# A change to a kernel

A Trainium2 kernel in raw Bass. Each change is traced through the code before it is run; then its result is given, and at the end why.

## The inputs

From the reference program:

~~~python
D_MODEL = 1024
BATCH = 1
SEQ = 256
DEPTH = 2
DEC_BATCH = 8
DEC_SEQ = 8
PAST_LEN = 2048
PAGE_SIZE = 128
N_RET_HEADS = 4
RET_DK = D_MODEL // N_RET_HEADS
RET_DV = 2 * RET_DK
RET_QK = N_RET_HEADS * RET_DK
RET_V = N_RET_HEADS * RET_DV
RET_CHUNK = 128
ROPE_BASE = 10000.0
D_CONV = D_MODEL
CONV_WIDTH = 31
D_FF = ((8 * D_MODEL // 3 + 255) // 256) * 256
N_IN = 2 * RET_QK + 2 * RET_V + 2 * D_CONV + 2 * D_MODEL
EPS = 1e-6
kernel_name = "retnet_conformer_gated_hybrid_step"
_drawn_inputs = setup_inputs
def setup_inputs(seed: int = 0) -> dict:
    key = jax.random.key(seed)
    ks = jax.random.split(key, 24)
    f32 = jnp.float32
    def nrm(k, shape, scale):
        return jax.random.normal(k, shape, f32) * scale
    def gain(k, shape):
        return 1.0 + 0.02 * jax.random.normal(k, shape, f32)
    return {
        "x_prompt": nrm(ks[0], (BATCH, SEQ, D_MODEL), 1.0),
        "x_sample": nrm(ks[1], (DEC_BATCH, DEC_SEQ, D_MODEL), 1.0),
        "state_ret": nrm(ks[2], (DEPTH, DEC_BATCH, N_RET_HEADS, RET_DK, RET_DV), 0.5),
        "state_conv": nrm(ks[3], (DEPTH, DEC_BATCH, CONV_WIDTH - 1, D_CONV), 0.5),
        "g_mix_pre": gain(ks[4], (DEPTH, D_MODEL)),
        "g_mix_post": gain(ks[5], (DEPTH, D_MODEL)),
        "g_ffn_pre": gain(ks[6], (DEPTH, D_MODEL)),
        "g_ffn_post": gain(ks[7], (DEPTH, D_MODEL)),
        "w_in": nrm(ks[8], (DEPTH, D_MODEL, N_IN), D_MODEL ** -0.5),
        "b_gate": nrm(ks[9], (DEPTH, 2 * D_MODEL), 0.02),
        "ret_gn_gain": gain(ks[10], (DEPTH, RET_V)),
        "w_ret_out": nrm(ks[11], (DEPTH, RET_V, D_MODEL), RET_V ** -0.5),
        "conv_w": nrm(ks[12], (DEPTH, CONV_WIDTH, D_CONV), CONV_WIDTH ** -0.5),
        "conv_b": nrm(ks[13], (DEPTH, D_CONV), 0.02),
        "conv_ln_g": gain(ks[14], (DEPTH, D_CONV)),
        "conv_ln_b": nrm(ks[15], (DEPTH, D_CONV), 0.02),
        "w_conv_out": nrm(ks[16], (DEPTH, D_CONV, D_MODEL), D_CONV ** -0.5),
        "w_o": nrm(ks[17], (DEPTH, D_MODEL, D_MODEL), D_MODEL ** -0.5),
        "w_ffn_gate": nrm(ks[18], (DEPTH, D_MODEL, D_FF), D_MODEL ** -0.5),
        "w_ffn_up": nrm(ks[19], (DEPTH, D_MODEL, D_FF), D_MODEL ** -0.5),
        "w_ffn_down": nrm(ks[20], (DEPTH, D_FF, D_MODEL), D_FF ** -0.5),
    }
def setup_inputs(seed=0):
    import zlib
    import numpy as np
    out = dict(_drawn_inputs(seed))
    spreads = {}
    factors = {'g_ffn_post': 3.184,
     'b_gate': 5.913,
     'ret_gn_gain': 3.303,
     'conv_ln_g': 2.692,
     'conv_ln_b': 3.048}
    for name, (base, spread) in spreads.items():
        noise = np.random.default_rng([zlib.crc32(name.encode()), seed]).standard_normal(out[name].shape)
        drawn = base * np.exp(spread * noise) if base else spread * noise
        out[name] = __import__('jax').numpy.asarray(drawn.astype(out[name].dtype))
    for name, factor in factors.items():
        out[name] = (out[name] * factor).astype(out[name].dtype)
    return out
~~~

## The kernel

This version passes the check below. Parts that the changes do not touch are left out, as marked.

~~~python
import itertools
import math
from contextlib import ExitStack
import numpy as np
import concourse.bass as bass
from concourse import mybir
F32 = mybir.dt.float32
F32R = mybir.dt.float32r
ALU = mybir.AluOpType
ACT = mybir.ActivationFunctionType
ds = bass.ds
P = 128
D = 1024
DEPTH = 2
SEQ = 256
DB, DS = 8, 8
PAST = 2048
T = SEQ + DB * DS
HEADS = 4
DK, DV = 256, 512
TAPS = 31
# ... lines 22 to 24 left out
KT = D // P
FT = FF // P
VT = HEADS * DV // P
UB = 8
RING = 4
SBUF_END = 229344
AHEAD = 3
U_CIN, U_HEAD, U_GB, U_RET, U_CO, U_WO, U_GU, U_DOWN, UNITS = 0, 16, 64, 72, 96, 104, 112, 156, 180
# ... lines 33 to 36 left out
RSTDS, RS_CONV, RS_POST, RS_FFN, RS_POST2 = 5, 1, 2, 3, 4
# ... lines 38 to 41 left out
FREE_PAIRS, H_TILES = 4, ((0, 1, 2), (3, 4, 5), (6, 7))
# ... lines 43 to 61 left out
    before = []
# ... lines 63 to 67 left out
QUADS, QUAD = 4, 4
# ... lines 69 to 73 left out
C_COS, C_SIN, C_MASK, C_KDEC, C_KS, C_KM, C_VS, C_VM, C_QDEC, C_CD, C_ID = 0, 320, 640, 2432, 2440, 2444, 2448, 2449, 2452, 2708, 2712
# ... lines 75 to 77 left out
G_MIXPRE, G_MIXPOST, G_FFNPRE, G_FFNPOST, G_GATE, G_RET, G_LNG, G_LNB, G_CB, G_CW = 0, 8, 16, 24, 32, 48, 64, 72, 80, 88
NPAR = G_CW + KT * TAPS
def program(nc, w, xin, consts, params, r_in, c_in, x_out, rp_out, rs_out, cp_out, cs_out):
    ctx = ExitStack()
    with ctx:
        def sem(name):
            return ctx.enter_context(nc.semaphore(name))
        at = [-(-nc.sbuf_base // 32) * 32]
        def sb(name, *shape, dtype=F32, offset=None):
            where = at[0] if offset is None else offset
            if offset is None:
                at[0] += -(-4 * math.prod(shape) // 32) * 32
            return nc.alloc_sbuf_tensor_at(name, [P, *shape], dtype, offset=where)
        wring = [sb(f"wring{i}", UB, P) for i in range(RING)]
        whi = [sb(f"whi{i}", UB, P, dtype=F32R) for i in range(RING)]
        wlo = [sb(f"wlo{i}", UB, P, dtype=F32R) for i in range(RING)]
# ... lines 94 to 99 left out
        sig = sb("sig", 4, T)
        tmp_at = at[0]
        tmp = sb("tmp", 4, T)
        con = sb("con", NCONST)
# ... lines 104 to 110 stand in the diff
        rs3, nm3 = sb("rs3", 3), sb("nm3", 3)
        sts = sb("sts", 2, P, dtype=F32R)
        sm = sb("sm", 2 * 4 * DS)
        shs = sb("shs", 2 * 4 * DS, dtype=F32R)
        qkv_at = at[0]
        qkv = sb("qkv", 8, T)
        sgb = sb("sgb", KT, T, offset=qkv_at)
        sq8 = sb("sq8", KT, T, offset=qkv_at)
        go_at = at[0]
        go = sb("go", VT, T)
        zhi = sb("zhi", KT, T, dtype=F32R, offset=go_at)
        zlo = sb("zlo", KT, T, dtype=F32R, offset=go_at + KT * T * 4)
        sqz = sb("sqz", KT, T, offset=go_at + KT * T * 4)
        uhi = sb("uhi", KT, T, dtype=F32R, offset=go_at)
        ulo = sb("ulo", KT, T, dtype=F32R, offset=go_at + KT * T * 4)
# ... lines 126 to 132 stand in the diff
        khs = sb("khs", 2, DK, dtype=F32R)
        vst = sb("vst", 2, DV, dtype=F32R)
        vhs = sb("vhs", 2, DV, dtype=F32R, offset=tmp_at)
        vtok = sb("vtok", 2, DV)
# ... lines 137 to 142 left out
        cw = sb("cw", KT * (1 + TAPS), offset=vdup_at)
# ... lines 144 to 146 left out
        past = sb("past", KT, DB, DS, offset=sg_at)
        ptap = sb("ptap", KT, DB, DS, offset=sg_at + KT * DB * DS * 4)
# ... lines 149 to 159 left out
        bank = [ctx.enter_context(nc.psum_tensor(f"bank{i}", [P, 512], F32)) for i in range(8)]
        aux = bank[4:7]
        X = bank[7]
# ... lines 163 to 166 left out
        lo_done = sem("lo_done")
        unit_done = sem("unit_done")
        aux_done = sem("aux_done")
        stat_done = sem("stat_done")
        sig_done = sem("sig_done")
        v_copied = sem("v_copied")
        sq_done = sem("sq_done")
        sq_paired = sem("sq_paired")
        x_halves = sem("x_halves")
        sq_halves = sem("sq_halves")
        ffn_up = sem("ffn_up")
        stat_read = sem("stat_read")
        rstd_done = sem("rstd_done")
        act_aux = sem("act_aux")
        zsig_done = sem("zsig_done")
# ... lines 182 to 188 stand in the diff
        bn_done, mv_done, ln_done, rs_done, nm_done, o_normed = (sem(n) for n in ("bn_done", "mv_done", "ln_done", "rs_done", "nm_done", "o_normed"))
        conv_sum = sem("conv_sum")
        g_hi, g_ready = sem("g_hi"), sem("g_ready")
        z_hi, z_ready = sem("z_hi"), sem("z_ready")
# ... lines 193 to 202 left out
        conv_norm = sem("conv_norm")
        ret_gated = sem("ret_gated")
        merge_step = sem("merge_step")
# ... lines 206 to 212 stand in the diff
        r_loaded = [sem(f"r_loaded{i}") for i in range(2)]
        r_stored = [sem(f"r_stored{i}") for i in range(2)]
        pst_stored = sem("pst_stored")
# ... lines 216 to 219 left out
            return sg if hd % 2 else sig
        def g_(c):
            return par[:, c:c + 1]
# ... lines 223 to 231 stand in the diff
                    sp.dma_start(wring[s][:, :, :], w[i * RING + s]).then_inc(w_ready[s], 16)
            for s in range(RING):
                sp.wait_ge(w_ready[s], (DEPTH * UNITS // RING + 1) * 16)
            for i, (k, n) in enumerate(MIX_GROUPS):
                sp.wait_ge(post_step, (DEPTH - 1) * POSTS + (POSTS0 + 2 * i + 2))
                sp.dma_start(x_out[:, k:k + n, :], x[:, k:k + n, :]).then_inc(x_stored, 16)
            sp.wait_ge(x_stored, len(MIX_GROUPS) * 16)
        @block.gpsimd
        def _(pool):
# ... lines 241 to 244 left out
            def past_taps(l, past, ptap, bias, weights, paced=False):
                weights = weights.rearrange("p (n k) -> p n k", n=KT)
                for k in range(PAD):
                    n = min(DS, PAD - k)
                    tap = weights[:, :, k:k + 1].rearrange("p n (b t) -> p n b t", b=1).to_broadcast([P, KT, DB, n])
                    if paced:
                        pool.wait_ge(unit_done, (l - 1) * UNITS + (U_GU + FFN_FIRST + k * TAP_UNITS // PAD))
                    if k:
                        pool.wait_ge(sample_conv_step, l * SAMPLE_OPS + 2 * k - 1)
                    pool.tensor_tensor(window(ptap if k else past, 0, n), window(us, k, n), tap, ALU.mult).then_inc(sample_conv_step, 1)
                    if k:
                        pool.wait_ge(sample_conv_step, l * SAMPLE_OPS + 2 * k)
                        pool.tensor_tensor(window(past, 0, n), window(past, 0, n), window(ptap, 0, n), ALU.add).then_inc(sample_conv_step, 1)
                bias = bias.rearrange("p (n b t) -> p n b t", b=1, t=1).to_broadcast([P, KT, DB, DS])
                pool.wait_ge(sample_conv_step, l * SAMPLE_OPS + PAST_OPS - 1)
                pool.tensor_tensor(window(us, 0, DS), past[:, :, :, :], bias, ALU.add).then_inc(sample_conv_step, 1)
            def new_taps(l, hd):
                weights = par[:, G_CW:G_CW + KT * TAPS].rearrange("p (n k) -> p n k", n=KT)
                out = acc[:, :, SEQ:T].rearrange("p n (b t) -> p n b t", b=DB)
                pool.wait_ge(unit_done, l * UNITS + U_HEAD + (hd + 1) * HEAD_UNITS + NEW_TAP_UNIT)
                for i in NEW_TAPS[hd]:
# ... lines 266 to 269 left out
                    pool.tensor_tensor(window(stap, 0, n), window(us, PAD, n), tap, ALU.mult).then_inc(sample_conv_step, 1)
# ... lines 271 to 298 left out
            def conv_pair_sum(l, pair):
# ... lines 300 to 304 left out
                else:
                    pool.wait_ge(sample_conv_step, (l + 1) * SAMPLE_OPS)
                a = acc[:, 0:2, :] if pair == 1 else pairs[:, :, :]
# ... lines 308 to 318 stand in the diff
                if l == 0:
# ... lines 320 to 326 stand in the diff
                pool.dma_start(cs_out[l], us[:, :, :, :]).then_inc(u_saved, 16)
                pool.wait_ge(u_saved, l * 32 + 32)
                for hd in range(HEADS - 1):
# ... lines 330 to 337 left out
                pool.wait_ge(sq_done, l * SQS + (SQ_CONV + KT))
# ... lines 339 to 341 left out
                if l + 1 < DEPTH:
                    pool.wait_ge(m_ready, l * 8 + 8)
                    load_past(l + 1)
                    pool.dma_start(cw[:, :], params[l + 1, :, G_CB:NPAR]).then_inc(cw_loaded, 16)
                    pool.wait_ge(u_loaded, l * 16 + 32)
                    pool.wait_ge(cw_loaded, l * 16 + 16)
                    past_taps(l + 1, past, ptap, cw[:, 0:KT], cw[:, KT:KT * (1 + TAPS)], paced=True)
# ... lines 349 to 355 stand in the diff
        def _(pe):
            def unit(l, q, j, g, rhs, k0=0, n=UB, start=True, stop=True, ready=None, between=None):
                pe.wait_ge(lo_done, l * UNITS + q * RING + (j + 1))
                for k in range(n):
                    if ready is not None:
                        ready(k0 + k)
                    hi, lo = rhs(k0 + k)
                    pe.matmul(bank[g][:, 0:T], whi[j][:, k, :], hi, start=start and k == 0, stop=False)
                    pe.matmul(bank[g][:, 0:T], whi[j][:, k, :], lo, start=False, stop=False)
                    mm = pe.matmul(bank[g][:, 0:T], wlo[j][:, k, :], hi, start=False, stop=stop and k == n - 1)
                    if k == n - 1:
                        mm.then_inc(unit_done, 1)
                    if between is not None:
                        between(k)
            def tile_of(hi, lo):
                return lambda k: (hi[:, k, :], lo[:, k, :])
            h_tile, u_tile = tile_of(hhi, hlo), tile_of(uhi, ulo)
            def first_units(l, q, rhs, hi_ready, ready, between=None):
                pe.wait_ge(lo_done, l * UNITS + (q * RING + AHEAD))
                for k in range(UB):
                    hi, lo = rhs(k)
                    hi_ready(k)
                    for j in range(AHEAD):
                        pe.matmul(bank[j][:, 0:T], whi[j][:, k, :], hi, start=(k == 0), stop=False)
                        pe.matmul(bank[j][:, 0:T], wlo[j][:, k, :], hi, start=False, stop=False)
                    ready(k)
                    for j in range(AHEAD):
                        mm = pe.matmul(bank[j][:, 0:T], whi[j][:, k, :], lo, start=False, stop=(k == UB - 1))
                        if k == UB - 1:
# ... lines 385 to 390 stand in the diff
            def square_mean(l, sq0, k):
                pe.wait_ge(sq_done, l * SQS + (sq0 + k + 1))
                return pe.matmul(X[:, 0:T], ones_d[:, :], sq8[:, k, :], start=False, stop=(k == KT - 1))
            def paired_square_mean(l, sub, i):
                pe.wait_ge(sq_paired, l * 6 + (3 * sub + i + 1))
                pe.matmul(X[:, 0:T], ones_d[:, :], sq8[:, 2 * i + 1, :], start=(i == 0), stop=False)
# ... lines 397 to 401 left out
            def stat(l, i, src, n, ones, sq=None, out=X):
                for k in range(n):
                    if sq is not None:
                        sq(k)
                    mm = pe.matmul(out[:, 0:T], ones[:, :], src(k), start=(k == 0), stop=(k == n - 1))
# ... lines 407 to 422 left out
            def early(l, hd, j, first=False):
                H = l * HEADS + hd
                ident = con[:, C_ID:C_ID + P]
                def value_rows(c):
                    for e in range(4):
                        mm = pe.transpose(aux[(A_V + c) % 3][:, e * P:(e + 1) * P], qkv[:, 4 + e, c * P:(c + 1) * P], ident)
                    mm.then_inc(aux_done, 1)
                if j == 8:
# ... lines 431 to 433 left out
                    for c in range(2):
                        for d in range(2):
                            mm = pe.transpose(aux[0][:, c * DK + d * P:c * DK + (d + 1) * P], qkv[:, 2 + d, c * P:(c + 1) * P], ident)
                    mm.then_inc(aux_done, 1)
                    pe.wait_ge(dup_ready, H * 6 + 2)
                    for g in range(2):
                        for d in range(2):
                            mm = pe.transpose(aux[1][:, g * DK + d * P:g * DK + (d + 1) * P], kdup[:, d, g, :], ident)
                    mm.then_inc(aux_done, 1)
                if j == 9:
# ... lines 444 to 449 left out
                    for g in range(2):
                        for d in range(2):
                            mm = pe.matmul(b[:, SEQ + P + 32 * g:SEQ + P + 32 * (g + 1)], kdup[:, d, g, :],
# ... lines 453 to 459 left out
                if j == 11:
                    pe.wait_ge(dup_ready, H * 6 + 6)
                    for g in range(2):
                        aux_free(H, A_VS + g)
                        for e in range(4):
                            mm = pe.transpose(aux[(A_VS + g) % 3][:, e * P:(e + 1) * P], vdup[:, e, g, :], ident)
                        mm.then_inc(aux_done, 1)
            def late_out(l, hd, p):
# ... lines 468 to 473 left out
                mm = pe.matmul(o[:, :], stm[:, p * P:(p + 1) * P], vtok[:, 0, :], start=True, stop=(p == 0))
                if p == 1:
                    mm = pe.matmul(o[:, :], stm[:, SEQ:SEQ + P], vtok[:, 1, :], start=False, stop=True)
# ... lines 477 to 483 left out
            def late_query(l, hd, q):
                pe.wait_ge(r_loaded[q % 2], (l * HEADS + hd) * 32 + (q // 2 + 1) * 16)
                for i in range(QUAD):
                    mm = pe.matmul(X[32 * i:32 * i + 2 * DS, :], qz[:, q % 2, q // 2 * QUAD + i, :], state[q % 2][:, i, :],
# ... lines 488 to 513 left out
            def late_prompt_state(l, hd, d):
# ... lines 515 to 517 left out
                for c in range(2):
                    mm = pe.matmul(ring(pos)[:, :], kdec[:, c, d * P:(d + 1) * P], vtok[:, c, :],
                                   start=(c == 0), stop=(c == 1))
                mm.then_inc(aux_done, 1)
# ... lines 522 to 537 left out
            def head(l, hd, first):
                H = l * HEADS + hd
                for j in range(HEAD_UNITS):
# ... lines 541 to 553 left out
                    unit(l, hd * 3 + (U_HEAD // RING + j // RING), j % RING, j % 4, h_tile,
                         between=None if first else lambda k: late(l, hd - 1, j, k))
                    early(l, hd, j, first)
            def h_read(l, k):
# ... lines 558 to 573 stand in the diff
                    return mm
                def x_both(k):
                    if k == 5:
                        x_half(0)
                    if k == 6:
                        x_half(1).then_inc(stat_done, 1)
# ... lines 580 to 603 stand in the diff
                    head(l, hd, False)
                for n in range(KT):
                    if n < 4:
                        pe.wait_ge(sg_ready, l * 16 + (13 + n))
# ... lines 608 to 612 left out
                    unit(l, u // RING, u % RING, n % 4, h_tile, between=lambda k: late(l, HEADS - 1, n, k))
                for n in range(KT):
# ... lines 615 to 621 left out
                    if n == 2:
                        pe.wait_ge(conv_sum, l * 7 + 4)
                        pe.matmul(X[:, 0:T], ones_d[:, :], pairs[:, 0, :], start=True, stop=True).then_inc(stat_done, 1)
# ... lines 625 to 632 left out
                    if n == 4:
                        pe.wait_ge(stat_read, l * STATS + (ST_CMEAN + 1))
                        pe.wait_ge(conv_sum, l * 7 + 7)
                        pe.matmul(X[:, 0:T], ones_d[:, :], sqz[:, 0, :], start=True, stop=True).then_inc(stat_done, 1)
# ... lines 637 to 648 left out
                for n in range(KT):
# ... lines 650 to 654 left out
                    unit(l, u // RING, u % RING, n % 4, h_tile,
                         ready=(lambda k: pe.wait_ge(m_ready, l * 8 + (k + 1))) if n == 0 else None,
                         between=lambda k: square_means(l, 0, SQ_POST, n, k))
                square_mean(l, SQ_POST, KT - 1).then_inc(stat_done, 1)
                keep_clock(12)
                def half_mean(i):
# ... lines 661 to 663 left out
                    for k in (4 * i, 4 * i + 1):
                        mm = pe.matmul(X[:, 0:T], ones_d[:, :], sq8[:, k, :], start=(k == 0), stop=(k == 5))
# ... lines 666 to 678 left out
                for n in range(KT):
# ... lines 680 to 683 left out
                    for p in range(3):
                        u = U_DOWN + 3 * n + p
                        unit(l, u // RING, u % RING, n % 4, tile_of(fhi, flo), k0=8 * p, n=min(8, FT - 8 * p),
                             start=(p == 0), stop=(p == 2),
                             ready=(lambda k: pe.wait_ge(f_ready, l * FT + (k + 1))) if n == 0 else None,
                             between=(lambda k: square_means(l, 1, SQ_POST2, n, k)) if p == 0 else None)
# ... lines 690 to 693 left out
        def _(act):
            def split(l, u):
                v = u + AHEAD
                s = v % RING
                act.wait_ge(w_ready[s], l * (UNITS // RING * 16) + (v // RING + 1) * 16)
                if v >= RING:
                    act.wait_ge(unit_done, l * UNITS + (v + 1 - RING))
                act.activation(whi[s][:, :, :], wring[s][:, :, :], ACT.Copy).then_inc(hi_done, 1)
            def gemm(l, u):
                act.wait_ge(unit_done, l * UNITS + (u + 1))
            def log_exp_table():
                act.preload_act_table_set("natural_log_exp_and_others")
# ... lines 706 to 756 left out
            def head(l, hd, first):
                H = l * HEADS + hd
                for j in range(HEAD_UNITS):
# ... lines 760 to 762 left out
                    if 4 <= j < 8:
# ... lines 764 to 766 left out
                        act.activation(qkv[:, j, :], bank[j % 4][:, 0:T], ACT.Copy).then_inc(v_copied, 1)
                    if j == 8:
                        act.wait_ge(rope_step, H * ROPES + ROPES)
                        act.wait_ge(v_copied, H * 4 + 4)
                        for t0, n, buf in ((2, 2, kdup), (4, 4, vdup)):
                            for i in range(n):
                                src = qkv[:, t0 + i, SEQ:T].rearrange("p (b o t) -> p b o t", b=DB, o=1).to_broadcast([P, DB, 4, DS])
                                act.activation(buf[:, i, :, :].rearrange("p g (b o t) -> p (g b) o t", b=4, o=4), src,
                                               ACT.Copy).then_inc(dup_ready, 1)
                    if j == 9:
                        act.wait_ge(aux_done, H * AUX_HEAD + (A_KTS + 1))
                        act.activation(khs[:, :, :], aux[1][:, :].rearrange("p (g d) -> p g d", g=2), ACT.Copy,
                                       scale=con[:, ds(hd + C_KS, 1)]).then_inc(k_signed, 1)
                    if j == 10:
                        act.wait_ge(sample_masked, H + 1)
                        act.activation(shs[:, :], sm[:, :], ACT.Copy, scale=col(C_SS, 1)).then_inc(score_signed, 1)
                    if j >= 8:
                        if first:
                            act.wait_ge(u_ready, l * 16 + (2 * (j - 4) + 2))
                        act.wait_ge(unit_done, l * UNITS + hd * HEAD_UNITS + (U_HEAD + j + 1))
                        act.activation(gates(hd)[:, j - 8, :], bank[j % 4][:, 0:T], ACT.Silu).then_inc(sg_ready, 1)
                    if j == 10:
                        for c in range(2):
                            act.wait_ge(aux_done, H * AUX_HEAD + (A_V + c + 1))
                            act.activation(vtok[:, c, :], aux[(A_V + c) % 3][:, :], ACT.Copy).then_inc(act_aux, 1)
                    if j == 11:
                        for g in range(2):
                            act.wait_ge(aux_done, H * AUX_HEAD + (A_VS + g + 1))
                            act.activation(vhs[:, g, :], aux[(A_VS + g) % 3][:, :], ACT.Copy, scale=col(C_VS, 1)).then_inc(v_signed, 1)
# ... lines 796 to 798 left out
            def squares_of_products(l, u0, ustep, sq0):
                for n in range(KT):
                    for p in range(ustep):
                        split(l, u0 + ustep * n + p)
                    act.wait_ge(unit_done, l * UNITS + (u0 + ustep * n + ustep))
                    act.activation(sq8[:, n, :], bank[n % 4][:, 0:T], ACT.Square).then_inc(sq_done, 1)
            def halves_of_h(l, tiles):
# ... lines 806 to 816 stand in the diff
            def half_of_z(l, k):
                act.wait_ge(conv_norm, l * 24 + (16 + k + 1))
                act.activation(zhi[:, k, :], acc[:, k, :], ACT.Copy).then_inc(z_hi, 1)
# ... lines 820 to 843 stand in the diff
                            act.wait_ge(u_ready, l * 16 + (2 * (n - 4) + 2))
                        gemm(l, U_CIN + 2 * n)
                        sigmoid(sig[:, n % 4, :], bank[(2 * n) % 4][:, 0:T])
                    split(l, U_CIN + 2 * n + 1)
# ... lines 848 to 852 left out
                for n in range(KT):
                    split(l, U_GB + n)
                    late(l, HEADS - 1, n, True)
                    gemm(l, U_GB + n)
                    sigmoid(sgb[:, n, :], bank[n % 4][:, 0:T], bias=g_(G_GATE + 8 + n))
                    if n >= 5:
                        c = n - 5
                        act.wait_ge(dve_aux, l * (HEADS * AUX_DVE) + AUX_DVE * (c + 1))
                        act.activation(ghi[:, 4 * c:4 * c + 4, :], go[:, 4 * c:4 * c + 4, :], ACT.Copy).then_inc(g_hi, 1)
                act.wait_ge(pst_stored, l * (HEADS * 16) + HEADS * 16)
                for j in range(4):
                    act.wait_ge(dve_aux, l * (HEADS * AUX_DVE) + (HEADS * AUX_DVE - 4 + j + 1))
                    act.activation(ghi[:, 12 + j, :], go[:, 12 + j, :], ACT.Copy).then_inc(g_hi, 1)
                for n in range(KT):
# ... lines 867 to 873 left out
                    if n == 2:
                        act.wait_ge(stat_done, l * STATS + (ST_CMEAN + 1))
                        act.activation(cmean[:, :], X[:, 0:T], ACT.Copy).then_inc(stat_read, 1)
                    if n == 3:
                        act.wait_ge(g_ready, l * 7 + 7)
                        for k in range(KT):
                            act.wait_ge(conv_norm, l * 24 + (k + 1))
                            act.activation(sqz[:, k, :], acc[:, k, :], ACT.Square).then_inc(sq_done, 1)
# ... lines 882 to 902 left out
                act.wait_ge(stat_done, l * STATS + (ST_POST + 1))
                rsqrt(l, X[:, 0:T], ST_POST, RS_POST)
                for i, (k0, n) in enumerate(MIX_GROUPS):
                    act.wait_ge(post_step, l * POSTS + (2 * i + 2))
                    for k in range(k0, k0 + n):
                        act.activation(hhi[:, k, :], x[:, k, :], ACT.Copy, scale=g_(G_FFNPRE + k)).then_inc(h_hi, 1)
                    for k in range(k0, k0 + n):
                        act.activation(sq8[:, k, :], x[:, k, :], ACT.Square).then_inc(sq_done, 1)
                act.wait_ge(stat_done, l * STATS + (ST_FFN + 1))
                rsqrt(l, X[:, 0:T], ST_FFN, RS_FFN)
                def f_half(n):
                    act.wait_ge(ffn_step, l * (2 * FT) + (2 * n + 2))
                    act.activation(fhi[:, n, :], tmp[:, n % 4, :], ACT.Copy).then_inc(f_hi, 1)
                split(l, U_GU + 1)
                for n in range(FT):
                    if n:
                        split(l, U_GU + 2 * n)
# ... lines 920 to 923 left out
                    if n:
                        split(l, U_GU + 2 * n + 1)
                f_half(FT - 1)
                log_exp_table()
                squares_of_products(l, U_DOWN, 3, SQ_POST2)
# ... lines 929 to 939 stand in the diff
        def _(dve):
            def lower(dst, value, hi):
                return dve.tensor_tensor(dst, value, hi.bitcast(F32), ALU.subtract)
            def split(l, u, hd=0):
                v = u + AHEAD
                s = v % RING
                if isinstance(hd, int):
                    dve.wait_ge(hi_done, l * UNITS + (v + 1 + hd * HEAD_UNITS))
                else:
                    dve.wait_ge(hi_done, l * UNITS + hd * HEAD_UNITS + (v + 1))
                lower(wlo[s][:, :, :], wring[s][:, :, :], whi[s][:, :, :]).then_inc(lo_done, 1)
            def h_value_of(l, k):
                dve.scalar_tensor_tensor(out=acc[:, k, :], in0=x[:, k, :], scalar=g_(G_MIXPRE + k), in1=rstd[:, :],
                                         op0=ALU.mult, op1=ALU.mult).then_inc(h_value, 1)
# ... lines 954 to 968 stand in the diff
                    tap = g_(G_CW + n * TAPS + k)
                    out, src = acc[:, n, 0:SEQ], up[:, n, k:k + SEQ]
                    if k == 0:
                        dve.tensor_scalar(out, src, tap, g_(G_CB + n), ALU.mult, ALU.add).then_inc(conv_step, 1)
                    else:
                        dve.wait_ge(conv_step, l * (KT * CONVS) + pair * (2 * CONVS) + (2 * (k - 1) + i + 1))
                        dve.scalar_tensor_tensor(out=out, in0=src, scalar=tap, in1=out, op0=ALU.mult, op1=ALU.add).then_inc(conv_step, 1)
            taps_done = [itertools.count() for l in range(DEPTH)]
# ... lines 977 to 979 left out
            def rope(l, hd, i, first):
# ... lines 981 to 983 left out
                dve.wait_ge(unit_done, l * UNITS + hd * HEAD_UNITS + (U_HEAD + 2 * i + 2))
# ... lines 985 to 987 left out
                for n, (a, b) in enumerate(((x1, cos), (x2, sin), (x1, sin), (x2, cos))):
                    dve.tensor_tensor(tmp[:, n, :], a, b, ALU.mult).then_inc(rope_step, 1)
                dve.wait_ge(rope_step, base + 2)
                dve.tensor_tensor(qkv[:, 2 * i, :], tmp[:, 0, :], tmp[:, 1, :], ALU.subtract).then_inc(rope_step, 1)
                dve.wait_ge(rope_step, base + 4)
                dve.tensor_tensor(qkv[:, 2 * i + 1, :], tmp[:, 2, :], tmp[:, 3, :], ALU.add).then_inc(rope_step, 1)
            def update(l, hd, i):
# ... lines 995 to 997 left out
                dve.scalar_tensor_tensor(out=st, in0=st, scalar=con[:, ds(hd + C_CD, 1)], in1=ring(pos)[:, :],
                                         op0=ALU.mult, op1=ALU.add).then_inc(dve_aux, 1)
# ... lines 1000 to 1085 left out
            def stacked_scores(l, hd):
                dve.wait_ge(score_signed, l * HEADS + hd + 1)
                if l or hd:
                    dve.wait_ge(stat_done, (l * HEADS + hd - 1) // HEADS * STATS + ((hd - 1) % HEADS + (ST_X + 1)))
# ... lines 1090 to 1123 left out
            dve.memset(sts[:, :, :].bitcast(F32), 0.0)
            dve.memset(ones_d[:, :], 1.0 / D).then_inc(memset_done, 1)
            dve.memset(eps[:, :], EPS).then_inc(memset_done, 1)
            def x_squares(l, i):
# ... lines 1128 to 1150 stand in the diff
                        if n == FREE_PAIRS - 1:
                            for k in H_TILES[n - 1]:
                                h_low_of(l, k)
                        dve.wait_ge(unit_done, l * UNITS + (U_CIN + 2 * n + 1))
                        dve.tensor_tensor(sig[:, n % 4, :], bank[(2 * n) % 4][:, 0:T], rstd[:, :], ALU.mult).then_inc(cin_step, 1)
                    split(l, U_CIN + 2 * n + 1)
                    dve.wait_ge(unit_done, l * UNITS + (U_CIN + 2 * n + 2))
# ... lines 1158 to 1164 stand in the diff
                    dve.tensor_tensor(us[:, n, :, PAD:PAD + DS], b[:, SEQ:T].rearrange("p (b t) -> p b t", b=DB),
                                      s[:, SEQ:T].rearrange("p (b t) -> p b t", b=DB), ALU.mult).then_inc(u_ready, 1)
                    if free and n < len(H_TILES):
                        for k in H_TILES[n]:
                            h_value_of(l, k)
                        if n:
                            for k in H_TILES[n - 1]:
                                h_low_of(l, k)
# ... lines 1173 to 1176 left out
                dve.wait_ge(con_loaded, 16)
# ... lines 1178 to 1259 left out
                def x_group(l, step, k, n):
                    y = tmp[:, k % 4:k % 4 + n, :]
                    scale = rstd[:, :].rearrange("p (o t) -> p o t", o=1).to_broadcast([P, n, T])
# ... lines 1263 to 1265 left out
                def x_low(k):
                    dve.wait_ge(h_hi, l * 16 + (8 + k + 1))
                    dve.scalar_tensor_tensor(out=hlo[:, k, :], in0=x[:, k, :], scalar=g_(G_FFNPRE + k), in1=hhi[:, k, :].bitcast(F32),
                                             op0=ALU.mult, op1=ALU.subtract).then_inc(h_ready, 1)
                def add_squares(i):
                    dve.wait_ge(sq_done, l * SQS + (SQ_FFN + 4 * i + 4))
# ... lines 1272 to 1285 left out
                dve.wait_ge(rstd_done, l * RSTDS + (RS_FFN + 1))
                for n in range(FT):
                    if n:
                        split(l, U_GU + 2 * n)
                    b = (2 * n) % 4
                    dve.wait_ge(unit_done, l * UNITS + (U_GU + 2 * n + 1))
                    dve.tensor_tensor(sig[:, n % 4, :], bank[b][:, 0:T], rstd[:, :], ALU.mult).then_inc(ffn_step, 1)
                    if n:
                        ffn_low(n - 1)
                        split(l, U_GU + 2 * n + 1)
                    dve.wait_ge(unit_done, l * UNITS + (U_GU + 2 * n + 2))
                    if n >= 4:
                        dve.wait_ge(f_ready, l * FT + (n - 3))
                    dve.tensor_tensor(tmp[:, n % 4, :], bank[b + 1][:, 0:T], rstd[:, :], ALU.mult).then_inc(ffn_up, 1)
                    dve.wait_ge(ffn_up, l * FT + (n + 1))
                    dve.wait_ge(sig_done, l * SIGS + (SIG_GATE + n + 1))
# ... lines 1302 to 1311 stand in the diff
                        continue
                    for low in LOWS[i]:
# ... lines 1314 to 1320 stand in the diff
    c = np.zeros((P, NCONST), np.float32)
    half = DK // 2
    freqs = (np.float32(10000.0) ** (-np.arange(half, dtype=np.float32) / np.float32(half))).astype(np.float32)
    pos = np.concatenate([np.arange(SEQ), np.tile(PAST + np.arange(DS), DB)]).astype(np.float32)
    ang = (pos[None, :] * freqs[:, None]).astype(np.float32).astype(np.float64)
    c[:, C_COS:C_COS + T], c[:, C_SIN:C_SIN + T] = np.cos(ang), np.sin(ang)
    scale = DK ** -0.5
    p = np.arange(P)
    for h in range(HEADS):
        g = float(np.log1p(-np.exp2(-5.0 - h)))
        j, i = p[:, None], np.arange(SEQ)[None, :]
        m = np.where(i >= j, np.exp(g * np.maximum(i - j, 0)), 0.0) * scale
# ... lines 1333 to 1373 left out
def kernel(x_prompt, x_sample, state_ret, state_conv, g_mix_pre, g_mix_post, g_ffn_pre, g_ffn_post, w_in, b_gate,
# ... lines 1375 to 1380 left out
    params = np.concatenate(
# ... lines 1382 to 1410 left out
~~~

## The check

Each version is built for the chip and then run in the instruction-level simulator with its race detector on. The run must end, and the outputs must be finite and agree with the reference within bounds. A version can fail by a data race, a semaphore race, a deadlock, NaN or inf, wrong values, a read of memory that it has not written, or a refusal by the build. The simulator fills memory that was never written with NaN and refuses most reads of bytes that still belong to an earlier tile. The race detector takes semaphore waits and drains, with what follows from them, as order. Queue order serves between TensorE's matmuls and transposes, except in the row-tile case below; on another engine it does not order a compute instruction's write after an earlier compute instruction's read, whatever the distance. It also counts as data races, when nothing orders them, two engines on one PSUM bank and 32-partition quadrant, reads included; two matmuls from different row tiles of one tiling mode into one bank and quadrant; and two Pool instructions in which different Q7 cores both read or both write the same 16 partitions, the cores being counted from each operand's start partition. A wait on an engine's compute instruction covers its earlier compute instructions. Most reads of SBUF or PSUM bytes last written under another tensor's name are refused, padding included.

## Change 1, to the kernel above

~~~diff
--- before.py
+++ after.py
@@ -104,7 +104,7 @@
         par = sb("par", NPAR)
         ones_d = sb("ones_d", P)
         eps = sb("eps", 1)
-        gpre = sb("gpre", KT)
+        gpre = sb("gpre", DEPTH, KT)
         qz = sb("qz", 2, DB, 2 * DS)
         bn = sb("bn", 3, 6)
         mv = sb("mv", 3, 2)
@@ -126,7 +126,6 @@
         up_at = at[0]
         up = sb("up", KT, SEQ + PAD)
         stap = sb("stap", KT, DB, DS, offset=go_at + (HEADS - 1) * 4 * T * 4)
-        past0 = sb("past0", KT, DB, DS, offset=go_at + (HEADS - 1) * 4 * T * 4 + KT * DB * DS * 4)
         head_at = at[0]
         kdec = sb("kdec", 2, DK)
         kst = sb("kst", 2, DK, dtype=F32R)
@@ -182,7 +181,7 @@
         dve_aux = sem("dve_aux")
         memset_done = sem("memset_done")
         pad_zeroed = sem("pad_zeroed")
-        gpre_loaded = sem("gpre_loaded")
+        gpre_loaded = [sem(f"gpre_loaded{l}") for l in range(DEPTH)]
         ux_hi, ux_ready, cin_step = sem("ux_hi"), sem("ux_ready"), sem("cin_step")
         h_value, h_hi, h_ready = sem("h_value"), sem("h_hi"), sem("h_ready")
         dup_ready, k_signed, v_signed = sem("dup_ready"), sem("k_signed"), sem("v_signed")
@@ -206,7 +205,8 @@
         y_copied = sem("y_copied")
         post_step = sem("post_step")
         ffn_step = sem("ffn_step")
-        x_loaded, par_loaded, con_loaded = sem("x_loaded"), sem("par_loaded"), sem("con_loaded")
+        x_loaded = [sem(f"x_loaded{i}") for i in range(2)]
+        par_loaded, con_loaded = sem("par_loaded"), sem("con_loaded")
         u_loaded = sem("u_loaded")
         u_saved = sem("u_saved")
         cw_loaded = sem("cw_loaded")
@@ -223,9 +223,10 @@
         block = ctx.enter_context(nc.Block())
         @block.sync
         def _(sp):
-            sp.dma_start(x[:, :, :], xin).then_inc(x_loaded, 16)
             for s in range(RING):
                 sp.dma_start(wring[s][:, :, :], w[s]).then_inc(w_ready[s], 16)
+                if s < 2:
+                    sp.dma_start(x[:, 4 * s:4 * s + 4, :], xin[:, 4 * s:4 * s + 4, :]).then_inc(x_loaded[s], 16)
             with sp.Fori(1, DEPTH * UNITS // RING + 1) as i:
                 for s in range(RING):
                     sp.wait_ge(lo_done, i * RING + (s + 1 - RING))
@@ -308,11 +309,12 @@
                 pool.tensor_tensor(pairs[:, :, :], a, acc[:, 2 * pair:2 * pair + 2, :], ALU.add).then_inc(conv_sum, 1)
             def load_past(l):
                 pool.dma_start(us[:, :, :, :], c_in[l]).then_inc(u_loaded, 16)
+            pool.dma_start(gpre[:, 0, :], params[0, :, G_MIXPRE:G_MIXPRE + KT]).then_inc(gpre_loaded[0], 16)
             pool.dma_start(par[:, :], params[0]).then_inc(par_loaded, 16)
             pool.wait_ge(w_ready[1], 16)
             load_past(0)
             pool.dma_start(con[:, :], consts).then_inc(con_loaded, 16)
-            pool.dma_start(gpre[:, :], params[1, :, G_MIXPRE:G_MIXPRE + KT]).then_inc(gpre_loaded, 16)
+            pool.dma_start(gpre[:, 1, :], params[1, :, G_MIXPRE:G_MIXPRE + KT]).then_inc(gpre_loaded[1], 16)
             for l in range(DEPTH):
                 for q in range(2):
                     load(l, q)
@@ -320,7 +322,7 @@
                     pool.wait_ge(par_loaded, 16)
                     pool.wait_ge(u_loaded, 16)
                     pool.wait_ge(h_ready, KT)
-                    past_taps(0, past0, stap, par[:, G_CB:G_CW], par[:, G_CW:NPAR])
+                    past_taps(0, past, ptap, par[:, G_CB:G_CW], par[:, G_CW:NPAR])
                 pool.wait_ge(u_ready, l * 16 + 16)
                 pool.dma_start(cp_out[l], up[:, :, :]).then_inc(u_saved, 16)
                 pool.wait_ge(sample_conv_step, l * SAMPLE_OPS + PAST_OPS)
@@ -349,7 +351,8 @@
                 pool.wait_ge(unit_done, l * UNITS + UNITS)
                 pool.wait_ge(y_copied, l * 16 + 16)
                 pool.dma_start(par[:, :], params[l + 1]).then_inc(par_loaded, 16)
-            pool.wait_ge(gpre_loaded, 16)
+            for l in range(DEPTH):
+                pool.wait_ge(gpre_loaded[l], 16)
             pool.wait_ge(par_loaded, (DEPTH + 1) * 16)
             pool.wait_ge(pst_stored, DEPTH * HEADS * 16)
         @block.tensor
@@ -385,6 +388,16 @@
                             mm.then_inc(unit_done, 1)
                     if between is not None:
                         between(k)
+            def opening_half(j, k0):
+                pe.wait_ge(lo_done, j + 1)
+                for k in range(k0, k0 + UB // 2):
+                    pe.wait_ge(ux_hi, k + 1)
+                    pe.matmul(bank[j][:, 0:T], whi[j][:, k, :], uhi[:, k, :], start=(k == 0), stop=False)
+                    pe.matmul(bank[j][:, 0:T], wlo[j][:, k, :], uhi[:, k, :], start=False, stop=False)
+                    pe.wait_ge(ux_ready, k + 1)
+                    mm = pe.matmul(bank[j][:, 0:T], whi[j][:, k, :], ulo[:, k, :], start=False, stop=(k == UB - 1))
+                if k == UB - 1:
+                    mm.then_inc(unit_done, 1)
             def keep_clock(n):
                 for i in range(n):
                     pe.matmul(aux[0][:, 0:P], ones_d[:, :], ones_d[:, :], start=True, stop=True)
@@ -558,16 +571,9 @@
                 pe.wait_ge(h_ready, l * 16 + (k + 1))
             pe.wait_ge(memset_done, 2)
             for l in range(DEPTH):
-                if l == 0:
-                    keep_clock(18)
-                    for k in (0, 1, 4, 5):
-                        pe.wait_ge(x_halves, k // 4 + 1)
-                        mm = pe.matmul(X[:, 0:T], ones_d[:, :], sq8[:, k, :], start=(k == 0), stop=(k == 5))
-                    mm.then_inc(stat_done, 1)
-                    keep_clock(12)
                 def x_half(i):
                     pe.wait_ge(x_halves, l * 2 + (i + 1))
-                    if i == 0:
+                    if l and i == 0:
                         pe.wait_ge(stat_read, l * STATS)
                     for k in (4 * i, 4 * i + 1):
                         mm = pe.matmul(X[:, 0:T], ones_d[:, :], sq8[:, k, :], start=(k == 0), stop=(k == 5))
@@ -580,24 +586,24 @@
                 def cin_round(i, rhs, scaled=True):
                     for j in range(4):
                         if not scaled:
-                            pe.wait_ge(cin_step, (l - 1) * (2 * FREE_PAIRS) + (4 * (i - 1) + j + 1))
+                            pe.wait_ge(cin_step, l * (2 * FREE_PAIRS) + (4 * (i - 1) + j + 1))
                         elif j % 2 == 0:
                             pe.wait_ge(sig_done, l * SIGS + i * 2 + (j // 2 - 1))
                         else:
                             pe.wait_ge(u_ready, l * 16 + i * 4 + (j - 3))
                         unit(l, i, j, j, rhs)
                 if l == 0:
-                    first_units(l, 0, h_tile, lambda k: pe.wait_ge(h_hi, l * 16 + (k + 1)), lambda k: h_read(l, k))
-                    unit(l, 0, AHEAD, AHEAD, h_tile)
-                    with pe.Fori(1, 4) as i:
-                        cin_round(i, h_tile)
+                    keep_clock(13)
+                    for j, k0 in ((0, 0), (1, 0), (0, 4), (1, 4)):
+                        opening_half(j, k0)
+                    unit(l, 0, 2, 2, u_tile, between=x_both)
                 else:
-                    first_units(l, 0, u_tile, lambda k: pe.wait_ge(ux_hi, (l - 1) * KT + (k + 1)), lambda k: pe.wait_ge(ux_ready, (l - 1) * KT + (k + 1)), between=x_both)
-                    unit(l, 0, AHEAD, AHEAD, u_tile)
-                    cin_round(1, u_tile, scaled=False)
-                    pe.wait_ge(h_ready, l * 16 + KT)
-                    cin_round(2, h_tile, scaled=False)
-                    cin_round(3, h_tile)
+                    first_units(l, 0, u_tile, lambda k: pe.wait_ge(ux_hi, l * KT + (k + 1)), lambda k: pe.wait_ge(ux_ready, l * KT + (k + 1)), between=x_both)
+                unit(l, 0, AHEAD, AHEAD, u_tile)
+                cin_round(1, u_tile, scaled=False)
+                pe.wait_ge(h_ready, l * 16 + KT)
+                cin_round(2, h_tile, scaled=False)
+                cin_round(3, h_tile)
                 pe.wait_ge(con_loaded, 16)
                 head(l, 0, True)
                 for hd in range(1, HEADS):
@@ -806,11 +812,6 @@
                 for k in tiles:
                     act.wait_ge(h_value, l * 8 + (k + 1))
                     act.activation(hhi[:, k, :], acc[:, k, :], ACT.Copy).then_inc(h_hi, 1)
-            log_exp_table()
-            act.wait_ge(x_loaded, 16)
-            for k in range(KT):
-                act.activation(sq8[:, k, :], x[:, k, :], ACT.Square).then_inc(sq_done, 1)
-            act.wait_ge(memset_done, 2)
             def merged_half(l, n):
                 act.wait_ge(merge_step, l * 16 + (2 * n + 2))
                 act.activation(hhi[:, n, :], acc2[:, n, :], ACT.Copy).then_inc(m_hi, 1)
@@ -820,24 +821,31 @@
             def first_split(s):
                 act.wait_ge(w_ready[s], 16)
                 act.activation(whi[s][:, :, :], wring[s][:, :, :], ACT.Copy).then_inc(hi_done, 1)
-            for s in range(AHEAD - 1):
-                first_split(s)
+            def opening_halves(k0):
+                act.wait_ge(x_loaded[k0 // 4], 16)
+                for k in range(k0, k0 + 4):
+                    act.activation(uhi[:, k, :], x[:, k, :], ACT.Copy, scale=gpre[:, 0, k:k + 1]).then_inc(ux_hi, 1)
+            log_exp_table()
+            first_split(0)
+            act.wait_ge(gpre_loaded[0], 16)
+            opening_halves(0)
+            first_split(1)
+            opening_halves(4)
+            first_split(2)
+            for k in range(KT):
+                act.activation(sq8[:, k, :], x[:, k, :], ACT.Square).then_inc(sq_done, 1)
+            act.wait_ge(memset_done, 2)
             for l in range(DEPTH):
-                if l:
-                    split(l, U_CIN)
+                split(l, U_CIN)
                 act.wait_ge(stat_done, l * STATS + 1)
                 rsqrt(l, X[:, 0:T], 0, 0)
-                if l == 0:
-                    first_split(AHEAD - 1)
-                if l == 0:
-                    halves_of_h(l, range(KT))
                 for n in range(KT):
-                    if l == 0 or n:
+                    if n:
                         split(l, U_CIN + 2 * n)
-                    if l and 0 < n <= len(H_TILES):
+                    if 0 < n <= len(H_TILES):
                         halves_of_h(l, H_TILES[n - 1])
-                    if l and n < FREE_PAIRS:
-                        act.wait_ge(cin_step, (l - 1) * (2 * FREE_PAIRS) + (2 * n + 1))
+                    if n < FREE_PAIRS:
+                        act.wait_ge(cin_step, l * (2 * FREE_PAIRS) + (2 * n + 1))
                         sigmoid(sig[:, n % 4, :], sig[:, n % 4, :])
                     else:
                         if n >= 4:
@@ -929,11 +937,11 @@
                 act.wait_ge(stat_done, l * STATS + (ST_POST2 + 1))
                 rsqrt(l, X[:, 0:T], ST_POST2, RS_POST2)
                 if l + 1 < DEPTH:
-                    act.wait_ge(gpre_loaded, 16)
+                    act.wait_ge(gpre_loaded[l + 1], 16)
                     for i, (k0, n) in enumerate(MIX_GROUPS):
                         act.wait_ge(post_step, l * POSTS + (POSTS0 + 2 * i + 2))
                         for k in range(k0, k0 + n):
-                            act.activation(uhi[:, k, :], x[:, k, :], ACT.Copy, scale=gpre[:, k:k + 1]).then_inc(ux_hi, 1)
+                            act.activation(uhi[:, k, :], x[:, k, :], ACT.Copy, scale=gpre[:, l + 1, k:k + 1]).then_inc(ux_hi, 1)
                         for k in range(k0, k0 + n):
                             act.activation(sq8[:, k, :], x[:, k, :], ACT.Square).then_inc(sq_done, 1)
         @block.vector
@@ -954,15 +962,10 @@
             def h_low_of(l, k):
                 dve.wait_ge(h_hi, l * 16 + (k + 1))
                 lower(hlo[:, k, :], acc[:, k, :], hhi[:, k, :]).then_inc(h_ready, 1)
-            def normalised(l):
-                dve.wait_ge(rstd_done, l * RSTDS + 1)
-                for k in range(KT + 1):
-                    if k < KT:
-                        h_value_of(l, k)
-                    if k == 0:
-                        first_split(AHEAD - 1)
-                    if k >= 1:
-                        h_low_of(l, k - 1)
+            def ux_low(l, k):
+                dve.wait_ge(ux_hi, l * KT + (k + 1))
+                dve.scalar_tensor_tensor(out=ulo[:, k, :], in0=x[:, k, :], scalar=gpre[:, l, k:k + 1], in1=uhi[:, k, :].bitcast(F32),
+                                         op0=ALU.mult, op1=ALU.subtract).then_inc(ux_ready, 1)
             def conv_tap(l, pair, k):
                 for i in range(2):
                     n = pair * 2 + i
@@ -1128,23 +1131,26 @@
                 dve.wait_ge(sq_done, l * SQS + (4 * i + 4))
                 dve.tensor_tensor(sq8[:, 4 * i:4 * i + 2, :], sq8[:, 4 * i:4 * i + 2, :], sq8[:, 4 * i + 2:4 * i + 4, :],
                                   ALU.add).then_inc(x_halves, 1)
-            for i in range(2):
-                x_squares(0, i)
             def first_split(s):
                 dve.wait_ge(hi_done, s + 1)
                 lower(wlo[s][:, :, :], wring[s][:, :, :], whi[s][:, :, :]).then_inc(lo_done, 1)
-            for s in range(AHEAD - 1):
-                first_split(s)
+            first_split(0)
+            for k in range(4):
+                ux_low(0, k)
+            first_split(1)
+            for k in range(4, KT):
+                ux_low(0, k)
+            first_split(2)
+            for i in range(2):
+                x_squares(0, i)
             for l in range(DEPTH):
                 dve.wait_ge(par_loaded, l * 16 + 16)
-                if l == 0:
-                    normalised(l)
                 dve.memset(up[:, :, 0:PAD], 0.0).then_inc(pad_zeroed, 1)
                 dve.wait_ge(u_loaded, l * 16 + 16)
                 dve.wait_ge(pad_zeroed, l + 1)
                 for n in range(KT):
                     split(l, U_CIN + 2 * n)
-                    free = l > 0 and n < FREE_PAIRS
+                    free = n < FREE_PAIRS
                     if free:
                         if n == 0:
                             dve.wait_ge(rstd_done, l * RSTDS + 1)
@@ -1158,7 +1164,7 @@
                     b, s = bank[(2 * n + 1) % 4], sig[:, n % 4, :]
                     if free:
                         dve.tensor_tensor(tmp[:, n % 4, :], b[:, 0:T], rstd[:, :], ALU.mult).then_inc(cin_step, 1)
-                        dve.wait_ge(cin_step, (l - 1) * (2 * FREE_PAIRS) + (2 * n + 2))
+                        dve.wait_ge(cin_step, l * (2 * FREE_PAIRS) + (2 * n + 2))
                         b = tmp[:, n % 4, :]
                     dve.wait_ge(sig_done, l * SIGS + (n + 1))
                     dve.tensor_tensor(up[:, n, PAD:PAD + SEQ], b[:, 0:SEQ], s[:, 0:SEQ], ALU.mult).then_inc(u_ready, 1)
@@ -1302,10 +1308,6 @@
                     dve.tensor_tensor(tmp[:, n % 4, :], tmp[:, n % 4, :], sig[:, n % 4, :], ALU.mult).then_inc(ffn_step, 1)
                 ffn_low(FT - 1)
                 post(1, RS_POST2, SQ_POST2, G_FFNPOST, U_DOWN, 3)
-                def ux_low(k):
-                    dve.wait_ge(ux_hi, l * KT + (k + 1))
-                    dve.scalar_tensor_tensor(out=ulo[:, k, :], in0=x[:, k, :], scalar=gpre[:, k:k + 1], in1=uhi[:, k, :].bitcast(F32),
-                                             op0=ALU.mult, op1=ALU.subtract).then_inc(ux_ready, 1)
                 for i, (k, n) in enumerate(MIX_GROUPS):
                     x_group(l, POSTS0 + 2 * i, k, n)
                     if l + 1 == DEPTH:
@@ -1314,7 +1316,7 @@
                         if low == 7:
                             for half in range(2):
                                 x_squares(l + 1, half)
-                        ux_low(low)
+                        ux_low(l + 1, low)
                 dve.wait_ge(post_step, l * POSTS + POSTS)
                 dve.wait_ge(sample_conv_step, l * NEW_OPS + (SAMPLE_OPS + PAST_OPS))
 def constants():
~~~

### Trace

1. Hunks in order.
- `gpre` grows from `KT` to `DEPTH, KT`: 32 to 64 bytes per partition.
- `past0` (in `go`) goes; `gpre_loaded` and `x_loaded` become lists of two.
- sync: `x` comes in two 4-tile DMAs after `wring[0]` and `wring[1]`.
- Pool: `gpre[:, 0, :]` is loaded first, `gpre[:, 1, :]` later; `past_taps(0, ...)` uses `past`, `ptap` at `sg_at`; the end waits both `gpre_loaded`.
- PE: `opening_half` added; the layer-0 statistic block removed; `x_half` skips `stat_read` at l=0; `cin_step`, `ux_hi`, `ux_ready` indices go from l-1 to l; layer 0 takes the free-pair path.
- ACT: opening order with `uhi` from `x`; loop conditions on l dropped.
- DVE: `normalised` becomes `ux_low(l, k)`; opening order; `free = n < FREE_PAIRS`.

2. New DMA sources. `gpre[:, 0, :]` is written by Pool's DMA, +16 on `gpre_loaded[0]`. ACT does `act.wait_ge(gpre_loaded[0], 16)` before `opening_halves(0)`. Each list entry has one DMA, so the multiple-of-16 rule that the Trainium skill's DMA page gives (only the full count means landed) is met. `x_loaded[k0 // 4]`: k0=0 gives entry 0 (tiles 0-3), k0=4 entry 1 (tiles 4-7). DVE reads `x` and `gpre` in `ux_low` with no DMA wait of its own; it waits `ux_hi` ≥ k+1, an increment ACT makes after those waits. Covered for k=0, 3, 4, 7. Entry 1 is waited in ACT's tail as `gpre_loaded[l + 1]` with l=0.

3. Operands. `gpre[:, 0, k:k + 1]` is [P, 1], legal as ACT scale and DVE scalar. `xin[:, 4:8, :]` matches `x[:, 4:8, :]`.

4. Does the opening deadlock? ACT: split 0, `ux_hi` 1-4, split 1, `ux_hi` 5-8, split 2 (`hi_done` 3), 8 squares, then `split(0, 0)`: v=3, slot 3, `w_ready[3]` ≥ 16, no `unit_done` wait since v < RING; `hi_done` 4; then `stat_done` ≥ 1. DVE: lo 1, `ux_ready` 1-4, lo 2, `ux_ready` 5-8, lo 3, then `x_squares` on `sq_done` 4 and 8 gives `x_halves` 1, 2; then `split(0, 0)` on `hi_done` 4 gives lo 4, then the rstd wait. PE: (0,0) needs lo 1 and ux 4; (1,0) lo 2; (0,4), (1,4) ux 8; unit 2 lo 3 and, at k=5 and 6, `x_halves` 1 and 2, then `stat_done` 1. ACT then continues. Unit 3 needs lo 4, given. No cycle.

5. `unit_done` order. `if k == UB - 1` uses the last k: 3 for k0=0 (no increment), 7 for k0=4. So unit 0 makes 1, unit 1 makes 2, unit 2 makes 3, unit 3 makes 4. ACT's overwrite of `whi[0]` (v=4) waits `unit_done` ≥ 1, which is unit 0's last matmul; unit 1's slot waits 2. Each release covers its readers.

6. PSUM groups. Bank 0 and bank 1 are open together, bank 2 and X together. Per the PSUM page of the Trainium skill, a start clears bits only in its own bank and quadrants, so these separate banks do not disturb one another. Start is at k=0 only, stop at k=7. X's group starts at k=0 and stops at k=5 of `sq8`. Skipping `stat_read` at l=0 drops a wait on `l * STATS` = 0, empty anyway.

7. Renumbered counts. `cin_step` rises 8 per layer (two per free pair, four pairs). Layer 0: pair 0 waits 1 (ACT) and 2 (DVE); pair 3 waits 7 and 8. Layer 1 adds 8. PE round 1 waits 1..4, round 2 waits 5..8; round 2 writes bank 0 after pair 2's read (step 5). Round 3, j=0: `sig_done` 5, pair 4; j=1: `u_ready` 10, pair 4's second increment. `ux_hi` is 8 after the opening and 16 after layer 0's tail; `ux_low(l + 1, low)` waits 8+low+1, PE in layer 1 waits `l * KT + k + 1` = 9..16. All agree.

8. Layer-0 `h`. At n=0, 1, 2 DVE makes tiles 0-2, 3-5, 6-7 into `acc`; ACT halves them at n=1, 2, 3; lows come at n=1, 2 and at the top of n=3. `h_ready` reaches 8 before PE round 2, which needs `cin_step` ≤ 8 and `lo_done` ≤ 12 from DVE. DVE at n=3 needs `h_hi` 8: ACT issues tile (6,7) before `cin_step` 7. No circular wait. `par_loaded` is waited before `g_(G_MIXPRE + k)`.

9. `sq8` and the go region. `uhi` fills go bytes 0-10240, `ulo` 10240-20480; the old `past0` lay at 17408-19456 and `stap` at 15360, inside `ulo`. With `past0` gone, the layer-0 taps no longer touch `ulo`. `stap` is used only from `new_taps`, which waits `unit_done` beyond head 0, after every `u_tile` unit. Closed by that wait.

10. `past` and `ptap` at `sg_at`: who else writes there? `past` takes bytes 0-2047, `ptap` 2048-4095; `sg` is the gate buffer of odd heads. First write of `past` is k=0 with n=8, so the whole tensor is written before the bias add; `ptap` is written before each read. No stale name. At l=0 no gate precedes it.

11. Does ACT's first `sg` write, head 1 j=8, follow Pool's last `past` read? Layer 1 has DVE's wait at the end of layer 0, `sample_conv_step` ≥ `SAMPLE_OPS + PAST_OPS`, which only the bias add of `past_taps(1)` meets. Layer 0 has no such link, since that wait comes after its heads. A link exists through state loads: Pool issues quads 0 and 1, then `past_taps(0)`, then waits `sample_conv_step` ≥ PAST_OPS. `late_query` for head 0, q=2 waits `r_loaded[0]` ≥ 32, which needs a load that Pool apparently issues only after that point. PE runs this among head 1's units, and ACT's gate waits `unit_done` there. The unit at which q=2 falls, and ACT's lines 760-762, are left out; the printed lines show no definite missing edge.

12. Deadlock through Pool: its `h_ready` ≥ 8 comes at n=3 of DVE, which needs no Pool step beyond loads already issued. The `us` writes of DVE start at PAD, while the taps read below 30. Disjoint.

13. Space: growth is 32 bytes and the total cannot be formed.

14. Forecast: counts, banks and ordering close throughout. The riskiest new access is ACT's write of `sg` in head 1 over `past`/`ptap`, closed as far as printed by `pe.wait_ge(r_loaded[q % 2], ...)` followed by the `unit_done` wait; if it were open it would be a data race. A pass is the likelier result.

Verdict before the run: it passes the check (chance of passing: 71 in 100).

### Result

The version passed the check. It also gave the right result on a Trainium2 chip.

## Why change 1 passed

A near version failed with a semaphore race:

~~~text
SemaphoreRace: Activation (I-9515) waits for semaphore $163 x_loaded >= 16, which can be met by SP (I-121) (incremented it to 16) and also by SP (I-123) (incremented it to 32): on hardware the wait may pass after either.
~~~

From that version to this one (the hunks that bear on the fault; one other is left out):

~~~diff
--- before.py
+++ after.py
@@ -182,5 +182,5 @@
         memset_done = sem("memset_done")
         pad_zeroed = sem("pad_zeroed")
-        gpre_loaded = sem("gpre_loaded")
+        gpre_loaded = [sem(f"gpre_loaded{l}") for l in range(DEPTH)]
         ux_hi, ux_ready, cin_step = sem("ux_hi"), sem("ux_ready"), sem("cin_step")
         h_value, h_hi, h_ready = sem("h_value"), sem("h_hi"), sem("h_ready")
@@ -206,5 +206,6 @@
         post_step = sem("post_step")
         ffn_step = sem("ffn_step")
-        x_loaded, par_loaded, con_loaded = sem("x_loaded"), sem("par_loaded"), sem("con_loaded")
+        x_loaded = [sem(f"x_loaded{i}") for i in range(2)]
+        par_loaded, con_loaded = sem("par_loaded"), sem("con_loaded")
         u_loaded = sem("u_loaded")
         u_saved = sem("u_saved")
@@ -226,5 +227,5 @@
                 sp.dma_start(wring[s][:, :, :], w[s]).then_inc(w_ready[s], 16)
                 if s < 2:
-                    sp.dma_start(x[:, 4 * s:4 * s + 4, :], xin[:, 4 * s:4 * s + 4, :]).then_inc(x_loaded, 16)
+                    sp.dma_start(x[:, 4 * s:4 * s + 4, :], xin[:, 4 * s:4 * s + 4, :]).then_inc(x_loaded[s], 16)
             with sp.Fori(1, DEPTH * UNITS // RING + 1) as i:
                 for s in range(RING):
@@ -309,10 +310,10 @@
             def load_past(l):
                 pool.dma_start(us[:, :, :, :], c_in[l]).then_inc(u_loaded, 16)
-            pool.dma_start(gpre[:, 0, :], params[0, :, G_MIXPRE:G_MIXPRE + KT]).then_inc(gpre_loaded, 16)
+            pool.dma_start(gpre[:, 0, :], params[0, :, G_MIXPRE:G_MIXPRE + KT]).then_inc(gpre_loaded[0], 16)
             pool.dma_start(par[:, :], params[0]).then_inc(par_loaded, 16)
             pool.wait_ge(w_ready[1], 16)
             load_past(0)
             pool.dma_start(con[:, :], consts).then_inc(con_loaded, 16)
-            pool.dma_start(gpre[:, 1, :], params[1, :, G_MIXPRE:G_MIXPRE + KT]).then_inc(gpre_loaded, 16)
+            pool.dma_start(gpre[:, 1, :], params[1, :, G_MIXPRE:G_MIXPRE + KT]).then_inc(gpre_loaded[1], 16)
             for l in range(DEPTH):
                 for q in range(2):
@@ -821,10 +823,10 @@
                 act.activation(whi[s][:, :, :], wring[s][:, :, :], ACT.Copy).then_inc(hi_done, 1)
             def opening_halves(k0):
-                act.wait_ge(x_loaded, 16 * (k0 // 4 + 1))
+                act.wait_ge(x_loaded[k0 // 4], 16)
                 for k in range(k0, k0 + 4):
                     act.activation(uhi[:, k, :], x[:, k, :], ACT.Copy, scale=gpre[:, 0, k:k + 1]).then_inc(ux_hi, 1)
             log_exp_table()
             first_split(0)
-            act.wait_ge(gpre_loaded, 16)
+            act.wait_ge(gpre_loaded[0], 16)
             opening_halves(0)
             first_split(1)
@@ -936,5 +938,5 @@
                 rsqrt(l, X[:, 0:T], ST_POST2, RS_POST2)
                 if l + 1 < DEPTH:
-                    act.wait_ge(gpre_loaded, 32)
+                    act.wait_ge(gpre_loaded[l + 1], 16)
                     for i, (k0, n) in enumerate(MIX_GROUPS):
                         act.wait_ge(post_step, l * POSTS + (POSTS0 + 2 * i + 2))
~~~

The place most easily broken is the split input load. `x` now arrives by two DMAs with only the load of `wring[1]` issued between them and no wait, and ACT must know which half has landed. The passing version gives each DMA its own semaphore: `.then_inc(x_loaded[s], 16)` and `act.wait_ge(x_loaded[k0 // 4], 16)`.

The near version let both DMAs raise one `x_loaded`, and ACT waited `16 * (k0 // 4 + 1)`, so 16 for the first half. The message says that this wait "can be met by SP (I-121)" and also by "SP (I-123)": the two DMA increments, unordered, so a count of 16 does not name tiles 0 to 3. The rule comes from the message and from the Trainium skill's page "DMA: Bandwidth & Descriptors": a DMA's increments come from up to 16 engines finishing independently, so two DMAs in flight on one semaphore can fill each other's count. On the chip the first `uhi` tiles could then be made from stale `x`; that is not run.

`gpre_loaded` had the same form, two DMAs and waits for 16 and 32. The list closes it too, though the message names only `x_loaded`. DVE's reads of `x` and `gpre` follow through `ux_hi`.

The trace in hindsight. The forecast was right. Step 2 decided it: one DMA per list entry, each waited at its full 16. Step 9 holds within each layer, where `new_taps` waits past that layer's `u_tile` units, but it covers one direction only: that layer 1's `ulo`, which DVE writes at the end of layer 0, follows layer 0's `new_taps` was not traced. The change leaves that direction as it was. Steps 10 and 11 rest on left-out lines (the `sg` layout, the state loads, ACT's 760-762), and step 11 left its order open. The pass settles in the simulator that no race is reported there; the correct chip result shows no harm in that run.

To carry over. When one load is split into several DMAs that are in flight together, check that each part a consumer waits for separately has its own semaphore, waited at the full 16.
